# A change to a kernel

A Trainium2 kernel in raw Bass. Each change is traced through the code before it is run; then its result is given, and at the end why.

## The inputs

From the reference program:

~~~python
D_MODEL = 1024
BATCH = 1
SEQ = 256
DEPTH = 2
N_BRANCH = 5
BRANCH_W = D_MODEL // 4
HG_HEADS = 4
HG_DK = BRANCH_W // HG_HEADS
HG_CHUNK = 64
CONF_K = 31
SC_K = 3
AT_HEADS = 4
AT_KV_HEADS = 2
AT_HD = BRANCH_W // AT_HEADS
AT_BLOCK = 128
AT_WINDOW = 128
REL_BUCKETS = 32
REL_MAX_DIST = 128
MEM_LEN = 256
MEM_HEADS = 4
MEM_HD = BRANCH_W // MEM_HEADS
EPS = 1e-6
IN_COLS = (
    BRANCH_W, BRANCH_W, BRANCH_W, BRANCH_W, BRANCH_W,
    BRANCH_W, BRANCH_W, BRANCH_W,
    BRANCH_W, BRANCH_W, BRANCH_W, BRANCH_W,
    BRANCH_W, AT_KV_HEADS * AT_HD, AT_KV_HEADS * AT_HD, BRANCH_W,
    BRANCH_W, BRANCH_W,
)
IN_WIDTH = sum(IN_COLS)
F32 = jnp.float32
HEAD_DIM = 64
ROPE_THETA = 10000.0
Q_BLOCK = 128
LN_EPS = 1e-5
NSA_HEADS = 8
NSA_KV_HEADS = 2
NSA_GROUP = NSA_HEADS // NSA_KV_HEADS
CMP_BLOCK = 32
CMP_STRIDE = 16
CMP_HIDDEN = 2 * HEAD_DIM
SLC_BLOCK = 64
SLC_TOPN = 16
WINDOW = 512
FORCE_BONUS = 1.0e4
MOBA_HEADS = 8
MOBA_BLOCK = 256
MOBA_TOPK = 3
SB_HEADS = 16
def setup_inputs(seed=0):
    out = dict(first_inputs(seed))
    for name, value in second_inputs(seed + 1).items():
        if name != "x":
            out[name + "_2"] = value
    return out
def setup_inputs(seed=0):
    import zlib
    import numpy as np
    out = dict(_drawn_inputs(seed))
    spreads = {}
    factors = {'conf_ln_b': 4.198,
     'attn_sink': 50.099,
     'mem_norm': 4.721,
     'nsa_cmp_pos_k_2': 64.0,
     'nsa_cmp_pos_v_2': 42.163,
     'moe_b_grp_2': 21.747,
     'moe_b_rt_2': 25.899,
     'hg_lb_logits': 2.794,
     'conf_dw_b': 4.245,
     'conf_ln_g': 3.189,
     'hg_onorm': 2.695,
     'rel_bias': 3.022}
    for name, (base, spread) in spreads.items():
        noise = np.random.default_rng([zlib.crc32(name.encode()), seed]).standard_normal(out[name].shape)
        drawn = base * np.exp(spread * noise) if base else spread * noise
        out[name] = jnp.asarray(drawn.astype(out[name].dtype))
    for name, factor in factors.items():
        out[name] = (out[name] * factor).astype(out[name].dtype)
    return out
~~~

## The kernel

This version passes the check below. Parts that the changes do not touch are left out, as marked.

~~~python
import math
from contextlib import ExitStack
import numpy as np
import concourse.bass as bass
from concourse import mybir
F32 = mybir.dt.float32
F32R = mybir.dt.float32r
I32 = mybir.dt.int32
U32 = mybir.dt.uint32
ALU = mybir.AluOpType
ACT = mybir.ActivationFunctionType
AX_X = mybir.AxisListType.X
P = 128
EPS = 1e-6
LN_EPS = 1e-5
NEG = -1.0e30
RING = 3
CW = 256
GSLOTS = 8
# ... lines 20 to 36 left out
def nth(seen, signal):
    seen[signal.name] = seen.get(signal.name, 0) + 1
    return seen[signal.name]
def build(nc, io, out_dram, stop=None):
    x_d, mem_d = io["x"], io["mem"]
    DEPTH, D = io["norm_pre"].shape
    S = x_d.shape[1]
    M = mem_d.shape[1]
    W = io["conf_ln_g"].shape[1]
    CONF_K, SC_K = io["conf_dw_w"].shape[1], io["sc_w"].shape[1]
    NBR = io["w_gate"].shape[1]
    AT_HEADS = io["attn_sink"].shape[1]
    REL_BUCKETS = io["rel_bias"].shape[0]
    T, KT, CT = S // P, D // P, W // P
    HD, HID_ = 64, io["moe_w_gate_2"].shape[3]
    HEADS = W // HD
    NCH = D // CW
    assert S == M == 256 and D == 1024 and W == CW == 256 and DEPTH == 2
    ALPHA = float((2 * DEPTH) ** 0.25)
    flat2 = lambda a: a.rearrange("p c n -> p (c n)")
    ctx = ExitStack()
    with ctx:
        sb = lambda name, shape, dt=F32: ctx.enter_context(nc.sbuf_tensor(name, shape, dt))
        sem = lambda name: ctx.enter_context(nc.semaphore(name))
        ring = sb("ring", [P, RING, KT * CW])
        X = sb("X", [P, T, D])
        wH, wL = (sb(name, [P, 2, KT * CW], F32R) for name in ("wH", "wL"))
        hH, hL = (sb(name, [P, KT, S], F32R) for name in ("hH", "hL"))
        SLOTS = 3 * P
# ... lines 66 to 72 left out
        gL, selR, _ = sb("gL", [P, KT, SLOTS], F32R), sb("selR", [P, T, SLOTS], F32R), sb("pad_m", [P, S])
# ... lines 74 to 76 left out
        gH, selT, _ = sb("gH", [P, KT, SLOTS], F32R), sb("selT", [P, 3, S], F32R), sb("pad_b", [P, S])
        YT, = beneath(("YT", [P, NBR, CT, S]))
        yR, _ = sb("yR", [P, 2, D], F32R), sb("pad_y", [P, 512])
# ... lines 80 to 84 left out
        L = sb("L", [P, 2, T, S])
# ... lines 86 to 94 left out
        gain = sb("gain", [P, 2, D])
# ... lines 96 to 98 left out
        small = sb("small", [P, 64])
        cst = sb("cst", [P, 8])
        sinkb = sb("sinkb", [P, DEPTH * AT_HEADS])
        rstd, mrstd = small[:, 4:6], small[:, 10:12]
        mx, negm, den, rden, esink = (small[:, 12 + 2 * i:14 + 2 * i] for i in range(5))
        XN = work[:, 0:2048].rearrange("p (t d) -> p t d", t=T)
# ... lines 105 to 125 left out
        banks = [ctx.enter_context(nc.psum_tensor(f"bank{i}", [P, 512], F32)) for i in range(8)]
# ... lines 127 to 133 left out
        NSA_H, KV = 8, 2
        MOBA_H, SB_H = 8, 16
# ... lines 136 to 143 left out
        VM = yflat[:, 0:1024].rearrange("p (t n) -> p t n", t=T)
# ... lines 145 to 169 left out
        bn = rt[:, 300:300 + T * NCH * 6].rearrange("p (t c n) -> p t c n", t=T, c=NCH)
        spare = flat2(L[:, 0])
        stat = small[:, 28:60]
        SQT = big[:, 0:2048]
        SKT = big[:, 2048:4096]
        SV_ = memflat.rearrange("p (t n) -> p t n", t=T)
# ... lines 176 to 197 left out
        ident_loaded, m_loaded, early_loaded, rel_loaded, small_loaded, gain_loaded, bias_loaded, sink_loaded, out_stored = map(
            sem, ("ident_loaded", "m_loaded", "early_loaded", "rel_loaded", "small_loaded", "gain_loaded", "bias_loaded", "sink_loaded", "out_stored"))
        consts_made, rstd_ready, normed, memL_ready, tanh_ready, fe_ready, lnf_ready = map(
# ... lines 201 to 203 left out
        x_ready, merged, max_ready, soft_exp, probs_ready, rel_stored, m_rstd, m_normed = map(
            sem, ("x_ready", "merged", "max_ready", "soft_exp", "probs_ready", "rel_stored", "m_rstd",
                  "m_normed"))
        cf_sq, cf_rstd, cf_n, cf_e, lb_exp, lb_in = map(
            sem, ("cf_sq", "cf_rstd", "cf_n", "cf_e", "lb_exp", "lb_in"))
        late_loaded, roped, trig_arg, trig_done, gelu_arg, gelu_tanh, gelu_done = map(
            sem, ("late_loaded", "roped", "trig_arg", "trig_done", "gelu_arg", "gelu_tanh", "gelu_done"))
        gelu_bias, ln_var, ln_rstd, cl_max, cl_exp, cl_ready, w_ready, sp_ln, sp_ready = map(
            sem, ("gelu_bias", "ln_var", "ln_rstd", "cl_max", "cl_exp", "cl_ready", "w_ready", "sp_ln",
                  "sp_ready"))
        rt_arg, rt_exp, rt_arg2, rt_exp2, combine_ready, g_tanh, h_ready = map(
            sem, ("rt_arg", "rt_exp", "rt_arg2", "rt_exp2", "combine_ready", "g_tanh", "h_ready"))
        split_ready, high_ready, out_split, rw_split, x_half, half_normed, gained_out, com_split = map(
            sem, ("split_ready", "high_ready", "out_split", "rw_split", "x_half", "half_normed", "gained_out", "com_split"))
        mask_made, summed, summed_high = map(sem, ("mask_made", "summed", "summed_high"))
        branch_loaded = [sem(f"branch{i}_loaded") for i in range(2)]
        ve_done, se_done, pool_done = map(sem, ("ve_done", "se_done", "pool_done"))
        uses = [0] * 8
        idle_banks = list(range(8))
        items = {}
        def open_bank(pe, key):
            b = idle_banks.pop(0)
            if uses[b]:
                pe.wait_ge(emptied[b], uses[b])
            uses[b] += 1
            items[key] = (b, uses[b])
            return banks[b]
        def fills(key):
            idle_banks.append(items[key][0])
            splits_by[key] = len(splits)
            return filled[items[key][0]], 1
        def filled_at(key):
            return filled[items[key][0]], items[key][1]
        def empties(key):
            return emptied[items[key][0]], 1
        def emptied_at(key):
            return emptied[items[key][0]], items[key][1]
        def own(signal):
            made[signal.name] = made.get(signal.name, 0) + 1
            return made[signal.name]
        chunks = []
        splits = []
        split_slot, split_prev, cast_by_scalar = [], [], []
# ... lines 247 to 252 stand in the diff
            return chunks[splits[split_no[name, l, i]]][1]
        def done_at(key):
            return ends[key] if key in ends else filled_at(key)
        def next_chunk(pe, parts, last_item):
            i = len(chunks)
            chunks.append((parts, last_item, None, CW))
            pe.wait_ge(*landed_at(i))
            return ring[:, i % RING, :]
        def split_tiles(slot):
            return (wH[:, slot, :], wL[:, slot, :]) if slot < 2 else (XHL[:, 0, :], XHL[:, 1, :])
        def next_split(pe, parts, last_item, width=CW, slots=(0, 1), scalar=False):
            n = len(splits)
            splits.append(len(chunks))
            chunks.append((parts, last_item, n, width))
            slot = min(slots, key=slot_order.index)
            slot_order.remove(slot)
            slot_order.append(slot)
            split_slot.append(slot)
            split_prev.append(slot_user[slot])
            cast_by_scalar.append(scalar)
            slot_user[slot] = last_item
            pe.wait_ge(split_ready, n + 1)
            return split_tiles(slot)
        def rows8(w, c0, n, at=0):
            return (at, n, w[:, c0:c0 + n].rearrange("(k p) n -> p k n", p=P))
# ... lines 278 to 287 left out
        rel_d = nc.dram_tensor("rel_spread", (AT_HEADS, P, 512), F32, kind="Internal")
        block = ctx.enter_context(nc.Block())
        AKV = 13
        BR_HG, BR_CF, BR_SC, BR_AT, BR_MEM = range(5)
        ORDER = (BR_SC, BR_HG, BR_MEM, BR_AT, BR_CF)
# ... lines 293 to 297 left out
        GATE_SEQ = [(n, j) for n in ORDER for j in range(NCH)]
        LEVELS = [128, 64, 32, 16, 8, 4, 2, 1, 0]
        ASTEPS = 2 * HEADS + 2
        TAPS = [(j, k) for j in range(CT) for k in range(CONF_K)]
        MEAN_AT, VAR_AT, CONF_AT = 7, 10, 12
        TAP_PLAN = [1] * (len(LEVELS) - 1) + [2] * ASTEPS
# ... lines 304 to 308 left out
        def out_key(i):
            kind, h = SOFT[i]
            return ("fo", h // 2 + (NSA_H // 2 if kind == "moba" else 0))
        last_soft = {out_key(i): i for i in range(len(SOFT))}
# ... lines 313 to 319 stand in the diff
        SEQ = [("S", 0), ("S", 1), ("D", 0), ("A", 0), ("A", 1), ("A", 2), ("D", 1), ("A", 3), ("B", 0), ("B", 1), ("D", 2),
               ("B", 2), ("B", 3), ("C", 0), ("C", 1), ("D", 3)]
        FIRST = dict(D=0, A=GE, B=2 * GE, C=3 * GE, S=N_EXP - 2)
# ... lines 323 to 332 left out
        n_x = 2 if stop == "block1" else 4 if stop == "moe0" else 2 + 2 * DEPTH
        @block.tensor
# ... lines 335 to 346 stand in the diff
                        if t == T - 1:
                            last.then_inc(*fills((tag, i)))
            def transposed(tag):
                return [emptied_at((tag, i)) for i in range(KT // 2)]
            def columns(key, parts, token_major=False, width=CW, arrivals=None, slots=(0, 1), scalar=False, mid=None):
                w_h, w_l = (a.rearrange("p (k n) -> p k n", k=KT) for a in next_split(eng, parts, key, width, slots, scalar))
                ps = open_bank(eng, key)
                for m in range(2):
                    for k in range(KT):
                        if arrivals and m == 0 and k * len(arrivals) % KT == 0:
                            eng.wait_ge(*arrivals[k * len(arrivals) // KT])
                        if token_major:
                            terms = [(h[:, k, m * P:(m + 1) * P], w[:, k, 0:width])
                                     for h, w in ((hH, w_h), (hH, w_l), (hL, w_h))]
                        else:
                            terms = [(w[:, k, m * P:(m + 1) * P], h[:, k, :])
                                     for w, h in ((w_h, hH), (w_h, hL), (w_l, hH))]
                        for i, (a, b) in enumerate(terms):
                            last = mm(ps[:, m * CW:m * CW + (width if token_major else S)], a, b,
                                      start=k == 0 and i == 0, stop=k == KT - 1 and i == 2)
# ... lines 367 to 372 stand in the diff
                for k in range(KT):
                    for i, (w, h) in enumerate(((w_h, hH), (w_h, hL), (w_l, hH))):
# ... lines 375 to 400 left out
            for l in range(DEPTH):
                transposes(("hT", l), XN, half_normed, normed)
                def project(key, arrivals=None):
                    w_in, w_kv, c0 = io["w_in"][l], io["w_mem_kv"][l], AKV * W
# ... lines 405 to 409 left out
                    elif key == "ak":
                        keys_values(("ak", l), ("av", l), [rows8(w_in, c0, W)])
                    else:
# ... lines 413 to 419 stand in the diff
                    both = [open_bank(eng, ("lev", l, i, par)) for par in range(2)]
                    for hh in range(2):
                        for q in range(2):
                            if LEVELS[i] == P:
                                s0, t0 = (P, 0) if q == 0 else (0, P)
# ... lines 425 to 530 left out
                for n in ORDER:
# ... lines 532 to 538 left out
                    for j in range(NCH):
# ... lines 540 to 556 left out
                        if g == VAR_AT:
# ... lines 558 to 560 left out
                            for j in range(CT):
# ... lines 562 to 570 stand in the diff
            HW_ = 2 * HD
# ... lines 572 to 574 left out
            o_km, o_vm = o_qm + MOBA_H * HD, o_qm + 2 * MOBA_H * HD
            def turned(i):
                if i == 0:
                    eng.wait_ge(late_loaded, 16 * n_late)
                eng.wait_ge(*emptied_at(("rope", i)))
# ... lines 580 to 588 stand in the diff
            def compress(c):
# ... lines 590 to 613 left out
            for i, c0 in ropes.items():
                if i in SHARED:
                    keys_values(("rope", i), ("v", i), [rows8(w_ab, c0, CW)])
                else:
                    columns(("rope", i), [rows8(w_ab, c0, CW)])
                turned(i - 1)
                if i in (5, 6):
# ... lines 621 to 630 stand in the diff
                ps = open_bank(eng, ("cl", par))
# ... lines 632 to 687 left out
            for i in range(0, len(SOFT) + 6, 2):
# ... lines 689 to 698 left out
                if 4 <= i < len(SOFT) + 4:
                    full_transpose(i - 4)
# ... lines 701 to 715 stand in the diff
                    if k % 2 == 0:
                        eng.wait_ge(*transposed(("mT", l))[k // 2])
                    for i, (a, b) in enumerate(((rwH, hH), (rwL, hH), (rwH, hL))):
# ... lines 719 to 723 left out
                acc = {}
# ... lines 725 to 928 left out
            moe(0)
# ... lines 930 to 941 stand in the diff
                    eng.wait_ge(*emptied_at(("sq", h // 4)))
# ... lines 943 to 951 left out
            def sb_cum(h):
                eng.wait_ge(sp_ready, nth(pe, sp_ready))
                sp = spb[h % 4]
                ps = open_bank(eng, ("sc2", h))
                mm(ps[:, 0:S], tri, sp[:, 0:S], start=True, stop=False)
                mm(ps[:, P:S], ones[:, :], sp[:, S:S + P], start=False, stop=True)
                mm(ps[:, S:S + P], tri, sp[:, S:S + P], start=True, stop=True).then_inc(*fills(("sc2", h)))
# ... lines 959 to 966 stand in the diff
                    for a in range(2):
                        last = mm(ps[a * HD:(a + 1) * HD, s * P:S], SV_[:, s, (h + a) * HD:(h + a + 1) * HD],
                                  sbw[(h + a) % 8][:, s * S:S + s * P], start=s == 0, stop=s == T - 1)
                last.then_inc(*fills(key))
            for i in range(0, SB_H + 4, 2):
                if i < SB_H:
                    sb_qk(i)
                if 2 <= i < SB_H + 2:
                    sb_cum(i - 2)
# ... lines 976 to 984 stand in the diff
            for t in range(T):
                sp.dma_start(X[:, t, :], x_d[0, t * P:(t + 1) * P, :]).then_inc(x_loaded[t], 16)
# ... lines 987 to 995 left out
            for i, (parts, _, _, _) in enumerate(chunks):
                if i >= RING:
                    _, last_item, n, _ = chunks[i - RING]
                    if n is None:
                        sp.wait_ge(*filled_at(last_item))
                    else:
                        sp.wait_ge(split_ready, n + 1)
                for at, n, src in parts:
                    if isinstance(src, tuple):
                        src = expert_rows(*src)
                    dst = ring[:, i % RING, :].rearrange("p (k n) -> p k n", k=src.shape[1])
# ... lines 1007 to 1016 stand in the diff
            g = nc.gpsimd
            for m, value in ((ones[:, :], 1.0), (meanW[:, :], 1.0 / W), (cst[:, 0:1], EPS), (cst[:, 1:2], 1.0),
                             (cst[:, 2:3], LN_EPS), (convs[:, :, :], 0.0), (scw[:, :, :], 0.0)):
# ... lines 1020 to 1030 left out
            for t in range(T):
                src = bass.AP(tensor=rel_d, offset=255 - P * t, ap=[[511, P], [P * 512, AT_HEADS], [1, S]])
                eng.dma_start(relb[:, :, t, :], src).then_inc(bias_loaded, 16)
            for l in range(DEPTH):
                if l:
                    eng.wait_ge(gained_out, NCH * l)
                eng.dma_start(gain[:, 0, :], io["norm_post"][l].partition_broadcast(P)).then_inc(gain_loaded, 16)
                for b, n in enumerate(ORDER):
                    if b < 2:
                        eng.wait_ge(*filled_at(("ho", l)))
                    else:
                        eng.wait_ge(*filled_at(("br", l, NCH * (b - 1) - 1)))
# ... lines 1043 to 1061 left out
                g.tensor_copy(KVc[c][:, KV, 0:CMP_BLOCK:2], PC[:, c, n_plain:n_plain + CMP_BLOCK // 2]).then_inc(pool_done, 1)
                eng.wait_ge(pool_done, own(pool_done))
            g.memset(GV, 0.0).then_inc(pads_made, 1)
            for i in range(2 * DEPTH):
                if i == 0:
                    eng.wait_ge(gained_out, NCH * DEPTH)
                else:
                    eng.wait_ge(x_ready, nth(po, x_ready))
                l, kind = i // 2, ("mix", "ffn")[i % 2]
                for a in range(2):
                    eng.dma_start(gain[:, a, :], io[f"ln_{kind}_{'gb'[a]}_2"][l].partition_broadcast(P))\
                        .then_inc(gain_loaded, 16)
        @block.scalar
        def _(eng):
            ac = {}
# ... lines 1077 to 1081 left out
            def rms_stats(src, dst, n, signal, at=0, arrives=lambda t: None):
                q, ln, r = (small[:, at + 2 * i:at + 2 * i + 2] for i in range(3))
                for t in range(T):
                    one = slice(t, t + 1)
# ... lines 1086 to 1092 left out
            def copy_out(key, dst, width=512, scale=1.0, part=P):
                eng.wait_ge(*filled_at(key))
                ps = banks[items[key][0]]
                act(dst, ps[0:part, 0:width], ACT.Copy, scale=scale).then_inc(*empties(key))
# ... lines 1097 to 1114 left out
            for l in range(DEPTH):
# ... lines 1116 to 1217 left out
                for i in range(ASTEPS):
                    if i < 2 * HEADS:
# ... lines 1220 to 1226 left out
                        for t in range(T):
                            ins = act(L[:, i % 2, t, :], src[:, t * S:(t + 1) * S], ACT.Exp, bias=negm[:, t:t + 1],
                                      accum_out=den[:, t:t + 1])
# ... lines 1230 to 1239 left out
                    if i == 1:
# ... lines 1241 to 1243 left out
                        act(KL[0], ps[:, :], ACT.Ln, bias=cst[:, 0:1]).then_inc(*empties(("hms", l)))
                        eng.wait_ge(*emptied_at(("hms", l)))
                        act(KL[0], KL[0], ACT.Exp, scale=-0.5).then_inc(h_rstd, 1)
# ... lines 1247 to 1259 stand in the diff
                act(QL[0][:, 0:S], ps[:, 0:S], ACT.Ln, bias=cst[:, 0:1]).then_inc(*empties(("cvar", l)))
                eng.wait_ge(*emptied_at(("cvar", l)))
                act(QL[0][:, 0:S], QL[0][:, 0:S], ACT.Exp, scale=-0.5).then_inc(cf_rstd, 1)
                eng.wait_ge(cf_rstd, own(cf_rstd))
                eng.wait_ge(cf_n, nth(ac, cf_n))
                act(QL[0], convc, ACT.Tanh, scale=0.5).then_inc(cf_e, 1)
# ... lines 1266 to 1306 stand in the diff
                    ps = banks[items[(tag, i)][0]]
                    act(flat2(hH[:, 2 * i:2 * i + 2, :]), ps[:, :], ACT.Copy).then_inc(high_ready, 1)
                    eng.wait_ge(high_ready, own(high_ready))
            eng.wait_ge(x_ready, nth(ac, x_ready))
            plain(("xT", 0))
            eng.wait_ge(pads_made, nth(ac, pads_made))
            eng.wait_ge(trig_arg, nth(ac, trig_arg))
# ... lines 1314 to 1347 left out
            for i in range(1, 9):
# ... lines 1349 to 1352 left out
                if i in SHARED:
                    eng.wait_ge(*filled_at(("v", i)))
                    ps = banks[items[("v", i)][0]]
                    act(VSW[:, :, (i - 3) * P:(i - 2) * P], ps[:, :].rearrange("p (t n) -> p t n", t=T)[:, :, 0:P],
                        ACT.Copy).then_inc(*empties(("v", i)))
                if i in (5, 6):
                    compressed(i - 5)
                if i == 7:
# ... lines 1361 to 1370 stand in the diff
                a = att[i % 4].rearrange("p (t n) -> p t n", t=T)
                ps = banks[items[("fq", i)][0]]
                for t in range(T):
                    n = (t + 1) * P
                    ins = act(a[:, t, 0:n], ps[:, t * S:t * S + n], ACT.Exp, bias=st[:, 2 + t:3 + t],
                              accum_out=st[:, 4 + t:5 + t])
# ... lines 1377 to 1389 left out
            def moe(l):
# ... lines 1391 to 1477 left out
                for e in range(2):
                    eng.wait_ge(h_ready, nth(ac, h_ready))
# ... lines 1480 to 1483 left out
            eng.wait_ge(x_ready, nth(ac, x_ready))
            plain(("xT", 1))
# ... lines 1486 to 1495 stand in the diff
                    eng.wait_ge(*emptied_at(("sc2", i - 3)))
                    a = sbw[(i - 3) % 8]
                    act(a, a, ACT.Exp).then_inc(w_ready, 1)
                    eng.wait_ge(w_ready, own(w_ready))
                if i < SB_H:
                    eng.wait_ge(*emptied_at(("sz2", i)))
                    sp = spb[i % 4]
# ... lines 1503 to 1515 left out
        def _(eng):
            ve = {}
            v = nc.vector
            tt, ts, stt = v.tensor_tensor, v.tensor_scalar, v.scalar_tensor_tensor
            def split_for(key, ahead=1):
                split_upto(min(len(splits), (splits_by[key] if key else 0) + ahead))
# ... lines 1522 to 1608 left out
            for l in range(DEPTH):
# ... lines 1610 to 1852 left out
                for g, (n, j) in enumerate(GATE_SEQ):
# ... lines 1854 to 1866 left out
                    first = n == ORDER[0]
                    stt(dst if first else tmp, gs, 1.0, ps[:, :], ALU.add, ALU.mult).then_inc(*empties(("br", l, g)))
                    split_for(("br", l, g))
                    eng.wait_ge(*emptied_at(("br", l, g)))
                    if not first:
                        done = summed if n == ORDER[-1] else ve_done
                        tt(dst, dst, tmp, ALU.add).then_inc(done, 1)
# ... lines 1874 to 1931 stand in the diff
            eng.wait_ge(ve_done, own(ve_done))
            v.tensor_copy(maskR[:, 1, :], causal).then_inc(mask_made, 1)
            eng.wait_ge(pads_made, nth(ve, pads_made))
# ... lines 1935 to 1937 left out
            ts(ang, ang, invf, None, ALU.mult).then_inc(ve_done, 1)
# ... lines 1939 to 1943 left out
            c1 = 6.28125
# ... lines 1945 to 2104 left out
            def moe(l):
# ... lines 2106 to 2290 left out
                layer_norm(ffn(l), 2 * l + 1)
            moe(0)
# ... lines 2293 to 2299 stand in the diff
                    split_for(("sc2", h))
# ... lines 2301 to 2356 left out
def packed(inputs):
    arrays = {name: np.ascontiguousarray(inputs[name]) for name in _INS}
    D, W = arrays["x"].shape[2], arrays["conf_ln_g"].shape[1]
    rows = []
# ... lines 2361 to 2374 left out
    HD, S, n_exp = arrays["hg_onorm"].shape[1], arrays["x"].shape[1], arrays["moe_w_gate_2"].shape[1]
# ... lines 2376 to 2378 left out
def kernel(**inputs):
# ... lines 2380 to 2382 left out
    arrays, io = {}, {}
    for name, a in packed(inputs).items():
        arrays[f"in_{name}"] = a
        io[name] = nc.dram_tensor(f"in_{name}", a.shape, mybir.dt.from_np(a.dtype), kind="ExternalInput").ap()
# ... lines 2387 to 2390 left out
~~~

## The check

Each version is built for the chip and then run in the instruction-level simulator with its race detector on. The run must end, and the outputs must be finite and agree with the reference within bounds. A version can fail by a data race, a semaphore race, a deadlock, NaN or inf, wrong values, a read of memory that it has not written, or a refusal by the build. The simulator fills memory that was never written with NaN and refuses most reads of bytes that still belong to an earlier tile. The race detector takes semaphore waits and drains, with what follows from them, as order. Queue order serves between TensorE's matmuls and transposes, except in the row-tile case below; on another engine it does not order a compute instruction's write after an earlier compute instruction's read, whatever the distance. It also counts as data races, when nothing orders them, two engines on one PSUM bank and 32-partition quadrant, reads included; two matmuls from different row tiles of one tiling mode into one bank and quadrant; and two Pool instructions in which different Q7 cores both read or both write the same 16 partitions, the cores being counted from each operand's start partition. A wait on an engine's compute instruction covers its earlier compute instructions. Most reads of SBUF or PSUM bytes last written under another tensor's name are refused, padding included.

## Change 1, to the kernel above

~~~diff
--- before.py
+++ after.py
@@ -247,6 +247,7 @@
         slot_user, slot_order = [None] * 3, [0, 1, 2]
         splits_by = {}
         ends = {}
+        gate_split, wide_split = {}, {}
         def landed_at(i):
             return landed[i % RING], 16 * sum(len(c[0]) for c in chunks[i % RING:i + 1:RING])
         def split_of(name, l, i):
@@ -313,7 +314,9 @@
         n_late = 4
         group_hot = rt[:, 72:80].rearrange("p (t g) -> p t g", t=T)
         SHARED = (0, 3, 4)
-        down_done, pads_made = map(sem, ("down_done", "pads_made"))
+        down_done, pads_made, part_done, x_part, half_squared = map(
+            sem, ("down_done", "pads_made", "part_done", "x_part", "half_squared"))
+        HALF = D // 2
         go_ready, ids_ready, mask_ready, sel_ready, xh_ready, xl_ready, act_high, s_tanh, hs_high, y_high, first_done, scattered = map(
             sem, ("go_ready", "ids_ready", "mask_ready", "sel_ready", "xh_ready", "xl_ready", "act_high", "s_tanh", "hs_high",
                   "y_high", "first_done", "scattered"))
@@ -335,12 +338,14 @@
         def _(eng):
             pe = {}
             mm = nc.tensor.matmul
-            def transposes(tag, src, first=None, second=None):
+            def transposes(tag, src, first=None, second=None, part=None):
                 open_ = [open_bank(eng, (tag, i)) for i in range(KT // 2)]
                 for t in range(T):
-                    if (first, second)[t] is not None:
-                        eng.wait_ge((first, second)[t], nth(pe, (first, second)[t]))
+                    if (first, part or second)[t] is not None:
+                        eng.wait_ge((first, part or second)[t], nth(pe, (first, part or second)[t]))
                     for i in range(KT // 2):
+                        if part is not None and t == T - 1 and i == KT // 4:
+                            eng.wait_ge(second, nth(pe, second))
                         for k in range(2):
                             last = nc.tensor.transpose(open_[i][:, k * S + t * P:k * S + (t + 1) * P],
                                                        src[:, t, (2 * i + k) * P:(2 * i + k + 1) * P], ident)
@@ -367,6 +372,32 @@
                     if m == 0 and mid is not None:
                         mid()
                 last.then_inc(*fills(key))
+            def wide(name, l, c, w, c0=0, arrivals=None, mid=None, scalar=()):
+                ps = {}
+                for part in range(2):
+                    ends_at = (name, l, c, T - 1) if part else (name, l, c, "part")
+                    rows = w[part * HALF:(part + 1) * HALF, c0 + c * 512:c0 + (c + 1) * 512]
+                    w_h, w_l = (a.rearrange("p (k n) -> p k n", k=KT // 2) for a in next_split(
+                        eng, [(0, None, rows.rearrange("(k p) n -> p k n", p=P))], ends_at, scalar=2 * c + part in scalar))
+                    wide_split[name, l, c, part] = len(splits) - 1
+                    for t in range(T):
+                        key = (name, l, c, t)
+                        if part == 0:
+                            ps[t] = open_bank(eng, key)
+                        for k in range(KT // 2):
+                            kk = part * KT // 2 + k
+                            if arrivals and t == 0 and kk * len(arrivals) % KT == 0:
+                                eng.wait_ge(*arrivals[kk * len(arrivals) // KT])
+                            for i, (a, b) in enumerate(((hH, w_h), (hH, w_l), (hL, w_h))):
+                                last = mm(ps[t][:, :], a[:, kk, t * P:(t + 1) * P], b[:, k, :], start=kk == 0 and i == 0,
+                                          stop=kk == KT - 1 and i == 2)
+                        if part:
+                            last.then_inc(*fills(key))
+                    if part == 0:
+                        last.then_inc(part_done, 1)
+                        ends[ends_at] = part_done, own(part_done)
+                        if mid is not None:
+                            mid()
             def keys_values(key_k, key_v, parts):
                 w_h, w_l = (a.rearrange("p (k n) -> p k n", k=KT) for a in next_split(eng, parts, key_v))
                 ps = open_bank(eng, key_k)
@@ -413,7 +444,8 @@
                         columns((key, l), [rows8(w_in, COL[key] * W, W)], key == "hi", arrivals=arrivals)
                 def gate(g):
                     n, j = GATE_SEQ[g]
-                    columns(("gate", l, g), [rows8(io["w_gate"][l, n], j * CW, CW)])
+                    columns(("gate", l, g), [rows8(io["w_gate"][l, n], j * CW, CW)], scalar=g >= GSLOTS + 2)
+                    gate_split[l, g] = len(splits) - 1
                 def level(i):
                     eng.wait_ge(level_ops, nth(pe, level_ops))
                     K_, Q_ = KL[i % 2], QL[i % 2]
@@ -562,9 +594,9 @@
                                 last = mm(ps[:, 0:S], meanW[:, :], QL[0][:, j * S:(j + 1) * S], start=j == 0,
                                           stop=j == CT - 1)
                             last.then_inc(*fills(key))
-                for j in range(NCH):
-                    columns(("out", l, j), [rows8(io["w_out"][l], j * CW, CW)], True,
-                            arrivals=[(merged, nth(pe, merged)) for _ in range(NCH)] if j == 0 else None)
+                for c in range(2):
+                    wide("out", l, c, io["w_out"][l], scalar=(1, 2, 3),
+                         arrivals=[(merged, nth(pe, merged)) for _ in range(NCH)] if c == 0 else None)
             if stop == "block1":
                 return
             w_ab = io["ab_w_in_2"][0]
@@ -580,9 +612,9 @@
                 ps = open_bank(eng, ("rot", i))
                 n = S if i in SHARED else 2 * S
                 mm(ps[:, 0:n], rot, raw[i % 2][:, 0:n], start=True, stop=True).then_inc(*fills(("rot", i)))
-            eng.wait_ge(x_ready, nth(pe, x_ready))
-            eng.wait_ge(x_half, nth(pe, x_half))
-            transposes(("xT", 0), X, x_half, x_ready)
+            for done in (x_half, x_part, x_ready):
+                eng.wait_ge(done, nth(pe, done))
+            transposes(("xT", 0), X, x_half, x_ready, x_part)
             columns(("rope", 0), [rows8(w_ab, o_kc, CW)], arrivals=transposed(("xT", 0)))
             columns("ga", [rows8(w_ab, o_ga, 3 * NSA_H)], True, 3 * NSA_H)
             ropes = {1: 0, 2: CW, 3: o_ks, 4: o_kw, 5: o_qm, 6: o_qm + CW, 7: o_km, 8: o_km + CW}
@@ -621,10 +653,7 @@
                     compress(i - 5)
                 elif i in (7, 8):
                     second_layer(i - 7)
-            for c in range(2):
-                columns(("vm", c), [rows8(w_ab, o_vm + c * CW, CW)], True)
-                if c == 0:
-                    turned(len(ropes))
+            wide("vm", 0, 0, w_ab, o_vm, mid=lambda: turned(len(ropes)))
             eng.wait_ge(*emptied_at("kcc"))
             eng.wait_ge(roped, len(ropes) + 1)
             for par in range(2):
@@ -701,15 +730,14 @@
                     full_transpose(i - 3)
                 if i == 6:
                     eng.wait_ge(*emptied_at("pct"))
-                    eng.wait_ge(*emptied_at(("vm", 1)))
+                    eng.wait_ge(*emptied_at(("vm", 0, 0, T - 1)))
                     eng.wait_ge(*emptied_at("vcc"))
                 if i >= 6:
                     full_pv(i - 6)
-            for j in range(NCH):
-                columns(("mix", 0, j), [rows8(io["ab_w_out_2"][0], j * CW, CW)], True,
-                        arrivals=[emptied_at(("fo", i)) for i in range(KT)] if j == 0 else None)
+            for c in range(2):
+                wide("mix", 0, c, io["ab_w_out_2"][0], arrivals=[emptied_at(("fo", i)) for i in range(KT)] if c == 0 else None)
             def moe(l):
-                transposes(("mT", l), X, x_half, x_ready)
+                transposes(("mT", l), X, x_half, x_ready, x_part)
                 eng.wait_ge(rw_split, nth(pe, rw_split))
                 ps = open_bank(eng, ("lg", l))
                 for k in range(KT):
@@ -930,12 +958,12 @@
             if stop == "moe0":
                 return
             w_sb = io["sb_w_in_2"][0]
-            transposes(("xT", 1), X, x_half, x_ready)
+            transposes(("xT", 1), X, x_half, x_ready, x_part)
             for c in range(NCH):
                 columns(("sq", c), [rows8(w_sb, c * CW, CW)], arrivals=transposed(("xT", 1)) if c == 0 else None)
                 columns(("sk", c), [rows8(w_sb, D + c * CW, CW)])
-            for c in range(NCH):
-                columns(("sv2", c), [rows8(w_sb, 2 * D + c * CW, CW)], True)
+            for c in range(2):
+                wide("sv2", 0, c, w_sb, 2 * D)
             def sb_qk(h):
                 ct = h // 2
                 if h % 4 == 0:
@@ -959,8 +987,9 @@
             def sb_pv(h):
                 for a in range(2):
                     eng.wait_ge(w_ready, nth(pe, w_ready))
-                if h % 4 == 0:
-                    eng.wait_ge(*emptied_at(("sv2", h // 4)))
+                if h % 8 == 0:
+                    for t in range(T):
+                        eng.wait_ge(*emptied_at(("sv2", 0, h // 8, t)))
                 key = ("so", h // 2)
                 ps = open_bank(eng, key)
                 for s in range(T):
@@ -976,9 +1005,8 @@
                     sb_cum(i - 1)
                 if i >= 4:
                     sb_pv(i - 4)
-            for j in range(NCH):
-                columns(("mix", 1, j), [rows8(io["sb_w_out_2"][0], j * CW, CW)], True,
-                        arrivals=[(out_split, 2 * i + 2) for i in range(KT // 2)] if j == 0 else None)
+            for c in range(2):
+                wide("mix", 1, c, io["sb_w_out_2"][0], arrivals=[(out_split, i + 1) for i in range(KT)] if c == 0 else None)
             moe(1)
         @block.sync
         def _(sp):
@@ -1007,10 +1035,13 @@
                     if n is not None:
                         dst = dst[:, :, at:at + n]
                     sp.dma_start(dst, src).then_inc(landed[i % RING], 16)
-            for t in range(T):
-                sp.wait_ge((x_half, x_ready)[t], n_x)
-                sp.dma_start(out_dram[0, t * P:(t + 1) * P, :], X[:, t, :]).then_inc(out_stored, 16)
-            sp.wait_ge(out_stored, 16 * T)
+            sp.wait_ge(x_half, n_x)
+            sp.dma_start(out_dram[0, 0:P, :], X[:, 0, :]).then_inc(out_stored, 16)
+            sp.wait_ge(x_part, n_x)
+            sp.dma_start(out_dram[0, P:S, 0:HALF], X[:, 1, 0:HALF]).then_inc(out_stored, 16)
+            sp.wait_ge(x_ready, n_x)
+            sp.dma_start(out_dram[0, P:S, HALF:], X[:, 1, HALF:]).then_inc(out_stored, 16)
+            sp.wait_ge(out_stored, 48)
         @block.gpsimd
         def _(eng):
             po = {}
@@ -1247,13 +1278,23 @@
                         eng.wait_ge(h_rstd, own(h_rstd))
                     if 1 <= i < 2 * HEADS + 1:
                         copy_out(("pt", l, i - 1), PT[:, (i - 1) % 2].rearrange("p s n -> p (s n)"))
+                def gate_high(g):
+                    if g >= len(GATE_SEQ):
+                        return
+                    n = gate_split[l, g]
+                    eng.wait_ge(*landed_at(splits[n]))
+                    eng.wait_ge(*done_at(split_prev[n]))
+                    act(split_tiles(split_slot[n])[0], ring[:, splits[n] % RING, :], ACT.Copy).then_inc(act_high, 1)
+                    eng.wait_ge(act_high, own(act_high))
                 for g in range(GSLOTS, GSLOTS + MEAN_AT):
                     gate(g)
+                    gate_high(g + 2)
                 eng.wait_ge(*emptied_at(("cmean", l)))
                 act(QL[0], convc, ACT.Square).then_inc(cf_sq, 1)
                 eng.wait_ge(cf_sq, own(cf_sq))
                 for g in range(GSLOTS + MEAN_AT, GSLOTS + VAR_AT):
                     gate(g)
+                    gate_high(g + 2)
                 load_table(LN_EXP)
                 eng.wait_ge(*filled_at(("cvar", l)))
                 ps = banks[items[("cvar", l)][0]]
@@ -1266,41 +1307,51 @@
                 eng.wait_ge(cf_e, own(cf_e))
                 for g in range(GSLOTS + VAR_AT, len(GATE_SEQ)):
                     gate(g)
+                    gate_high(g + 2)
+                def wide_high(name, l, c, part):
+                    n = wide_split[name, l, c, part]
+                    eng.wait_ge(*landed_at(splits[n]))
+                    eng.wait_ge(*done_at(split_prev[n]))
+                    act(split_tiles(split_slot[n])[0], ring[:, splits[n] % RING, :], ACT.Copy).then_inc(act_high, 1)
+                    eng.wait_ge(act_high, own(act_high))
+                wide_high("out", l, 0, 1)
                 for j in range(NCH):
                     eng.wait_ge(summed, nth(ac, summed))
                     act(flat2(hH[:, 2 * j:2 * j + 2, :]), flat2(MT[:, 2 * j:2 * j + 2, :]), ACT.Copy).then_inc(summed_high, 1)
                     eng.wait_ge(summed_high, own(summed_high))
                 load_table(LN_EXP)
-                q8 = stat[:, 0:T * NCH].rearrange("p (t j) -> p t j", t=T)
+                wide_high("out", l, 1, 0)
+                squares = stat[:, 0:2 * T].rearrange("p (t c) -> p t c", t=T)
                 scrap = flat2(PT[:, 0])
-                for j in range(NCH):
-                    eng.wait_ge(*filled_at(("out", l, j)))
-                    ps = banks[items[("out", l, j)][0]]
-                    eng.wait_ge(gained_out, nth(ac, gained_out))
+                for c in range(2):
                     for t in range(T):
-                        ins = act(scrap[:, 0:CW], ps[:, t * CW:(t + 1) * CW], ACT.Square, scale=0.5,
-                                  accum_out=q8[:, t, j:j + 1])
-                        if t < T - 1:
-                            ins.then_inc(se_done, 1)
-                            eng.wait_ge(se_done, own(se_done))
-                    ins.then_inc(*empties(("out", l, j)))
-                    eng.wait_ge(*emptied_at(("out", l, j)))
-                for t in range(T):
-                    act(scrap[:, 0:NCH], q8[:, t, :], ACT.Copy, accum_out=small[:, t:t + 1]).then_inc(se_done, 1)
-                    eng.wait_ge(se_done, own(se_done))
-                act(small[:, 2:4], small[:, 0:2], ACT.Ln, scale=1.0 / D, bias=cst[:, 0:1]).then_inc(se_done, 1)
-                eng.wait_ge(se_done, own(se_done))
-                act(rstd, small[:, 2:4], ACT.Exp, scale=-0.5).then_inc(rstd_ready, 1)
-                eng.wait_ge(rstd_ready, own(rstd_ready))
+                        key, one = ("out", l, c, t), slice(t, t + 1)
+                        eng.wait_ge(*filled_at(key))
+                        squared = (half_squared, se_done)[c]
+                        act(scrap, banks[items[key][0]][:, :], ACT.Square, scale=0.5,
+                            accum_out=squares[:, t, c:c + 1]).then_inc(squared, 1)
+                        eng.wait_ge(squared, own(squared))
+                        if c == 0:
+                            continue
+                        eng.wait_ge(*emptied_at(("out", l, 0, t)))
+                        eng.wait_ge(gained_out, NCH * l + 2 + t + 1)
+                        act(small[:, 2 + t:3 + t], squares[:, t, 1:2], ACT.Ln, scale=1.0 / D,
+                            bias=stat[:, 12 + t:13 + t]).then_inc(*empties(key))
+                        eng.wait_ge(*emptied_at(key))
+                        act(rstd[:, one], small[:, 2 + t:3 + t], ACT.Exp, scale=-0.5).then_inc(rstd_ready, 1)
+                        eng.wait_ge(rstd_ready, own(rstd_ready))
+                    if c == 0:
+                        wide_high("out", l, 1, 1)
             if stop == "block1":
                 return
             def ln_rsqrt():
                 load_table(LN_EXP)
-                eng.wait_ge(ln_var, nth(ac, ln_var))
-                act(stat[:, 8:10], stat[:, 5:8:2], ACT.Ln, bias=cst[:, 2:3]).then_inc(se_done, 1)
-                eng.wait_ge(se_done, own(se_done))
-                act(stat[:, 10:12], stat[:, 8:10], ACT.Exp, scale=-0.5).then_inc(ln_rstd, 1)
-                eng.wait_ge(ln_rstd, own(ln_rstd))
+                for t in range(T):
+                    eng.wait_ge(ln_var, nth(ac, ln_var))
+                    act(stat[:, 8 + t:9 + t], stat[:, 5 + 2 * t:6 + 2 * t], ACT.Ln, bias=cst[:, 2:3]).then_inc(se_done, 1)
+                    eng.wait_ge(se_done, own(se_done))
+                    act(stat[:, 10 + t:11 + t], stat[:, 8 + t:9 + t], ACT.Exp, scale=-0.5).then_inc(ln_rstd, 1)
+                    eng.wait_ge(ln_rstd, own(ln_rstd))
             def plain(tag):
                 for i in range(KT // 2):
                     eng.wait_ge(*filled_at((tag, i)))
@@ -1361,10 +1412,8 @@
                     copy_out("kcc", kcc, KV * NC_)
                 if i == 8:
                     spread_values()
-            for c in range(2):
-                eng.wait_ge(*filled_at(("vm", c)))
-                ps = banks[items[("vm", c)][0]]
-                act(VM[:, :, c * CW:(c + 1) * CW], ps[:, :].rearrange("p (t n) -> p t n", t=T), ACT.Copy).then_inc(*empties(("vm", c)))
+            for t in range(T):
+                copy_out(("vm", 0, 0, t), VM[:, t, :])
             def soft_exps(i):
                 eng.wait_ge(max_ready, nth(ac, max_ready))
                 st = stat[:, 8 * (i % 4):8 * (i % 4) + 8]
@@ -1486,10 +1535,9 @@
             for c in range(NCH):
                 copy_out(("sq", c), SQT[:, c * 512:(c + 1) * 512], scale=HD ** -0.5)
                 copy_out(("sk", c), SKT[:, c * 512:(c + 1) * 512])
-            for c in range(NCH):
-                eng.wait_ge(*filled_at(("sv2", c)))
-                ps = banks[items[("sv2", c)][0]]
-                act(SV_[:, :, c * CW:(c + 1) * CW], ps[:, :].rearrange("p (t n) -> p t n", t=T), ACT.Copy).then_inc(*empties(("sv2", c)))
+            for c in range(2):
+                for t in range(T):
+                    copy_out(("sv2", 0, c, t), SV_[:, t, c * 512:(c + 1) * 512])
             load_table(LN_EXP)
             for i in range(SB_H + 3):
                 if 3 <= i:
@@ -1874,58 +1922,54 @@
                         eng.wait_ge(done, own(done))
                     if n == ORDER[-1] and j:
                         merged_low(j - 1)
+                    if n == ORDER[-1] and j == 2:
+                        split_for(("br", l, len(GATE_SEQ) - 1), 2)
                 merged_low(NCH - 1)
-                for j in range(NCH):
-                    split_for(("out", l, j))
-                    eng.wait_ge(*filled_at(("out", l, j)))
-                    ps = banks[items[("out", l, j)][0]]
-                    if j == 0:
-                        eng.wait_ge(gain_loaded, 16 * (l + 1))
-                    ins = stt(XN[:, :, j * CW:(j + 1) * CW], ps[:, :].rearrange("p (t n) -> p t n", t=T), 0.5,
-                              gain[:, 0, j * CW:(j + 1) * CW].unsqueeze(1).to_broadcast([P, T, CW]), ALU.mult, ALU.mult)
-                    ins.then_inc(gained_out, 1)
-                    eng.wait_ge(gained_out, own(gained_out))
-                eng.wait_ge(rstd_ready, nth(ve, rstd_ready))
-                for t in range(T):
-                    done = (x_half, x_ready)[t]
-                    stt(X[:, t, :], XN[:, t, :], rstd[:, t:t + 1], X[:, t, :], ALU.mult, ALU.add).then_inc(done, 1)
-                    eng.wait_ge(done, own(done))
+                squares = stat[:, 0:2 * T].rearrange("p (t c) -> p t c", t=T)
+                eng.wait_ge(gain_loaded, 16 * (l + 1))
+                for c in range(2):
+                    cols = slice(c * 512, (c + 1) * 512)
+                    for t in range(T):
+                        key = ("out", l, c, t)
+                        split_for(key, 2 if (c, t) == (0, 1) else 1)
+                        eng.wait_ge(*filled_at(key))
+                        stt(XN[:, t, cols], banks[items[key][0]][:, :], 0.5, gain[:, 0, cols], ALU.mult, ALU.mult).then_inc(gained_out, 1)
+                        eng.wait_ge(gained_out, own(gained_out))
+                        if c == 0:
+                            eng.wait_ge(half_squared, nth(ve, half_squared))
+                            ts(stat[:, 12 + t:13 + t], squares[:, t, 0:1], 1.0 / D, EPS, ALU.mult, ALU.add).then_inc(*empties(key))
+                            eng.wait_ge(*emptied_at(key))
+                            continue
+                        eng.wait_ge(rstd_ready, nth(ve, rstd_ready))
+                        for d0, d1, done in ((0, D, x_half),) if t == 0 else ((0, HALF, x_part), (HALF, D, x_ready)):
+                            stt(X[:, t, d0:d1], XN[:, t, d0:d1], rstd[:, t:t + 1], X[:, t, d0:d1], ALU.mult, ALU.add).then_inc(done, 1)
+                            eng.wait_ge(done, own(done))
             if stop == "block1":
                 return
             def layer_norm(sources, n):
-                for key, t0, t1, c0, c1 in sources:
-                    split_for(key)
+                eng.wait_ge(gain_loaded, 16 * (DEPTH + 2 * (n + 1)))
+                for i, (key, t, c, ahead) in enumerate(sources):
+                    cols = slice(c * 512, (c + 1) * 512)
+                    split_for(key, ahead)
                     eng.wait_ge(*filled_at(key))
-                    ps = banks[items[key][0]]
-                    src = ps[:, :] if t1 - t0 == 1 else ps[:, :].rearrange("p (t n) -> p t n", t=T)
-                    a, b = (X[:, t0, c0:c1], XN[:, t0, c0:c1]) if t1 - t0 == 1 else (X[:, :, c0:c1], XN[:, :, c0:c1])
-                    stt(b, a, ALPHA, src, ALU.mult, ALU.add).then_inc(*empties(key))
-                    split_for(key)
+                    stt(XN[:, t, cols], X[:, t, cols], ALPHA, banks[items[key][0]][:, :], ALU.mult, ALU.add).then_inc(*empties(key))
                     eng.wait_ge(*emptied_at(key))
-                    for t in range(t0, t1):
-                        ins = v.bn_stats(bn[:, t, c0 // (c1 - c0), :], XN[:, t, c0:c1])
-                ins.then_inc(ve_done, 1)
-                eng.wait_ge(ve_done, own(ve_done))
-                for t in range(T):
-                    ins = v.bn_aggr(stat[:, 4 + 2 * t:6 + 2 * t], bn[:, t, 0:D // (c1 - c0), :])
-                    if t == 0:
-                        ins.then_inc(ve_done, 1)
-                        eng.wait_ge(ve_done, own(ve_done))
-                ins.then_inc(ln_var, 1)
-                eng.wait_ge(ln_var, own(ln_var))
-                eng.wait_ge(gain_loaded, 16 * (DEPTH + 2 * (n + 1)))
-                for t in range(T):
+                    v.bn_stats(bn[:, t, c, :], XN[:, t, cols]).then_inc(ve_done, 1)
+                    eng.wait_ge(ve_done, own(ve_done))
+                    if c == 0:
+                        continue
+                    v.bn_aggr(stat[:, 4 + 2 * t:6 + 2 * t], bn[:, t, 0:2, :]).then_inc(ln_var, 1)
+                    eng.wait_ge(ln_var, own(ln_var))
                     stt(XN[:, t, :], XN[:, t, :], stat[:, 4 + 2 * t:5 + 2 * t], gain[:, 0, :],
                         ALU.subtract, ALU.mult).then_inc(ve_done, 1)
                     eng.wait_ge(ve_done, own(ve_done))
-                    if t == 0:
-                        eng.wait_ge(ln_rstd, nth(ve, ln_rstd))
-                    done = (x_half, x_ready)[t]
-                    stt(X[:, t, :], XN[:, t, :], stat[:, 10 + t:11 + t], gain[:, 1, :], ALU.mult, ALU.add)\
-                        .then_inc(done, 1)
-                    eng.wait_ge(done, own(done))
-            mix = lambda l: [(("mix", l, j), 0, T, j * CW, (j + 1) * CW) for j in range(NCH)]
-            ffn = lambda l: [(("acc", l, t, h), t, t + 1, h * 512, (h + 1) * 512) for t in range(T) for h in range(2)]
+                    eng.wait_ge(ln_rstd, nth(ve, ln_rstd))
+                    for d0, d1, done in ((0, D, x_half),) if t == 0 else ((0, HALF, x_part), (HALF, D, x_ready)):
+                        stt(X[:, t, d0:d1], XN[:, t, d0:d1], stat[:, 10 + t:11 + t], gain[:, 1, d0:d1], ALU.mult, ALU.add)\
+                            .then_inc(done, 1)
+                        eng.wait_ge(done, own(done))
+            mix = lambda l: [(("mix", l, c, t), t, c, 2 if (c, t) == (0, 1) else 1) for c in range(2) for t in range(T)]
+            ffn = lambda l: [(("acc", l, t, c), t, c, 1) for t in range(T) for c in range(2)]
             low_parts(("xT", 0))
             split_for(("rope", 0))
             v.tensor_copy(maskR[:, 0, :], ident).then_inc(ve_done, 1)
@@ -2293,7 +2337,7 @@
             if stop == "moe0":
                 return
             low_parts(("xT", 1))
-            split_for(("sv2", NCH - 1))
+            split_for(("sv2", 0, 1, T - 1), 2)
             for i in range(SB_H + 3):
                 if i >= 3:
                     h = i - 3
~~~

### Trace

1. Hunks in order.
- Setup: adds the dicts `gate_split` and `wide_split`, the semaphores `part_done`, `x_part`, `half_squared`, and `HALF` = 512.
- `transposes`: waits `x_part` before the first half of token tile 1, and `second` from i = 2.
- `wide`: takes one 512-column strip as two chunks of 512 rows, over two PSUM banks (one per t).
- `gate`: gates 10 to 19 get their high cast from ScalarE through `act_high`.
- "out", "vm", "mix" and "sv2" move to `wide`, with their evacuations.
- SP: the final store becomes three DMAs, total 48.
- ScalarE: gains `gate_high`, `wide_high`, and a per-tile Square/Ln/Exp on "out". `ln_rsqrt` goes per t.
- VectorE: `split_for` with other aheads, "out" scaled per (c, t), `layer_norm` per (source, t), X written in halves.

2. Chunk size in `wide`. `rows` is [512, 512], rearranged with p=128 to [128, 4, 512], which is 2048 elements per partition. That equals `KT * CW` = 8·256. Its offset is 0 and its n is None, so the DMA skips the slicing. `w_h` viewed with k=4 is [P, 4, 512]. One matmul output is 512 fp32, one bank, within the limit of the Trainium skill's PSUM page. Shapes close.

3. Accumulation groups. For t=0, part 0 runs k 0..3 with start at kk=0. Part 1 runs kk 4..7 with stop at 7. t=1 has its own bank, so two groups stay open at once but in different banks. The first start clears only its own bank. This holds.

4. Slot reuse. Part 0 ends at key (name, l, c, "part"), recorded in `ends` as `part_done, own(part_done)`. The increment sits on part 0's last matmul, t=1. Part 1's slot ends at (name, l, c, 1), through `filled`. With slots (0, 1), strip 1 part 0 takes the slot of strip 0 part 0, and `done_at` finds `part_done`. Matmuls complete in order on TensorE, so the t=0 reads are covered.

5. Could the splits deadlock? Let N be the splits through the last gate. At j == 2 of the last branch VectorE asks for N+2, "out" (0,0) and (0,1). The second is a ScalarE cast made by `wide_high("out", l, 0, 1)`, before ScalarE's first `summed` wait and after its gates. In layer 0 gate 19 would need slot 19 % 8 = 3 if the left-out `gate` uses GSLOTS slots, and branch step 11 is finished by then. `splits_by` at ("out", l, 0, 0) is N+2, so ahead 1 asks N+3, matched by `wide_high(…, 1, 0)` after the summed loop. At (0, 1), ahead 2 asks N+4, matched by `wide_high(…, 1, 1)` after both strip-0 squares. ScalarE's strip-0 squares wait only on `filled_at(key)`. No cycle shows in the printed lines; the split body itself is left out.

6. Gate casts. `gate_high(g + 2)` for g = 8..17 gives 10..19, and 20 and 21 return. PE marks `g >= GSLOTS + 2` = 10. Ten each. Its slot's previous user is expected to be gate g, filled already. The order of cast increments matches split order.

7. Who may read an "out" bank, and when? The removed ScalarE code had `eng.wait_ge(gained_out, nth(ac, gained_out))` before its Square, so VectorE's read came first. The new ScalarE code is
`eng.wait_ge(*filled_at(key))`, then `act(scrap, banks[items[key][0]][:, :], ACT.Square, ...)`, and the count on `gained_out` comes after it, only for c = 1.
VectorE does `eng.wait_ge(*filled_at(key))`, then `stt(XN[:, t, cols], banks[items[key][0]][:, :], 0.5, ...)`, and waits `half_squared` after that read. Does something else order the two reads?

8. Run it with l = 0.
- (c, t) = (0, 0): before its `stt`, VectorE runs `split_for(key, 1)`, which waits for the cast of `wide_high(…, 1, 0)`. That cast precedes ScalarE's Square, so it says nothing about the Square's completion. Both engines then pass on the same `filled` value. Unordered.
- (0, 1): ahead 2 makes VectorE wait for `wide_high(…, 1, 1)`, after both squares and their own waits. Ordered, if the left-out split body waits on `act_high`.
- (1, 0): ScalarE's Square follows `wide_high(…, 1, 1)` and filled (1, 0). VectorE follows its own (0, 1) work and the same filled value. Neither waits on the other. ScalarE's wait on `gained_out` ≥ 4·0+2+0+1 = 3 guards only the Ln. Unordered.
- (1, 1): ScalarE has passed `gained_out` ≥ 3, which covers VectorE's earlier `stt` only. VectorE has passed `rstd_ready` for t=0, before ScalarE's second Square. Unordered.
All 128 partitions are read by both, so every quadrant of the bank is shared. The PSUM page states that ScalarE-read with VectorE-read on one bank and quadrant collides, and the check counts reads. This is a fault on three of the four tiles in each layer.

9. The statistic exchange. `squares[:, t, 0:1]` is written by Square and read by `ts` after `half_squared`. `stat[:, 12 + t]` is read as bias after `emptied_at(("out", l, 0, t))`. `scrap` is 512 wide, and each Square waits on its own increment. `gained_out` counts 4 per layer, matching `NCH * l` and the Pool waits. Sound.

10. `layer_norm`. `mix` lists (0,0), (0,1), (1,0), (1,1). bn entries are 0:2, with c as index, and each `bn_stats` now waits on its own increment. The `ln_var` and `ln_rstd` pairs advance once per t on both engines. Only VectorE reads the "mix" banks, then frees them. No conflict here.

11. Final store and X. `x_part` and `x_ready` each reach 6 with `n_x` = 6: two from the block-1 layers and four norms. Three DMAs give 48. "rope" transposes consume two counts of each semaphore: one in the explicit loop and one in `transposes`, as DEPTH 2 needs.

12. "vm" and "sv2". `copy_out` of 512 columns into `VM[:, t, :]` matches the 1024 floats of `yflat`. `sb_pv` waits both t at h = 0 and 8, where the head columns cross 512. These hold.

13. Weighing. The shapes, counts and slot hand-overs close, and no cycle appears in the printed code. The lost order between ScalarE's Square and VectorE's `stt` on the same "out" bank depends on no schedule: no wait connects them. It is met in layer 0, at tile (0, 0), before later stages. Left-out split and gate bodies could hide another fault, but they cannot order these reads after the cast. The forecast is a PSUM bank conflict reported as a data race.

Verdict before the run: it fails with a data race (chance of passing: 4 in 100).

### Result

The version failed with a data race.

~~~text
PsumBankConflict: PSUM bank conflict (core 0): Activation READ(bank2) and the earlier DVE READ(bank2) both use PSUM bank 2, partitions 0-31, and nothing orders them: the earlier instruction is DVE instruction #353 and engine Activation is only synchronized with DVE instructions through #351.
Prior Instruction I-13590 : DVE TensorScalarPtr wait:S[bank2_filled]>=15 out=[dt.float32@work_set:[[4096, 128], [1, 512]]] in=[dt.float32@bank2_set:[[512, 128], [1, 512]], 0.5, dt.float32@gain_set:[[2048, 128], [1, 512]]] op0=AluOpType.mult reverse0=False op1=AluOpType.mult reverse1=False apply_transpose=False is_tensor_scalar_addr=False is_scalar_tensor_tensor=True is_tensor_tensor_scan=False negate_second_output=False  update:S[gained_out]++1
Current Instruction I-11140 : ACT Activation wait:S[bank2_filled]>=15 out=[dt.float32@PT_set:[[1024, 128], [1, 512]], dt.float32@small_set+28:[[64, 128], [1, 1]]] in=[dt.float32@bank2_set:[[512, 128], [1, 512]], 0, 0.5, 0] func=ActivationFunctionType.Square  update:S[half_squared]++1
~~~

## Trying a fix

Step 8 found this fault. ACT's Square, instruction I-11140, and DVE's `stt`, I-13590 (#353), both read bank2 after the same `bank2_filled` >= 15. ACT is synchronized only through #351. Moving `gained_out` before Square requires moving VectorE's ahead-2 `split_for` after its read, or tile (0, 1) deadlocks.

~~~diff
--- before.py
+++ after.py
@@ -1328,4 +1328,5 @@
                         key, one = ("out", l, c, t), slice(t, t + 1)
                         eng.wait_ge(*filled_at(key))
+                        eng.wait_ge(gained_out, NCH * l + 2 * c + t + 1)
                         squared = (half_squared, se_done)[c]
                         act(scrap, banks[items[key][0]][:, :], ACT.Square, scale=0.5,
@@ -1335,5 +1336,4 @@
                             continue
                         eng.wait_ge(*emptied_at(("out", l, 0, t)))
-                        eng.wait_ge(gained_out, NCH * l + 2 + t + 1)
                         act(small[:, 2 + t:3 + t], squares[:, t, 1:2], ACT.Ln, scale=1.0 / D,
                             bias=stat[:, 12 + t:13 + t]).then_inc(*empties(key))
@@ -1932,8 +1932,8 @@
                     for t in range(T):
                         key = ("out", l, c, t)
-                        split_for(key, 2 if (c, t) == (0, 1) else 1)
                         eng.wait_ge(*filled_at(key))
                         stt(XN[:, t, cols], banks[items[key][0]][:, :], 0.5, gain[:, 0, cols], ALU.mult, ALU.mult).then_inc(gained_out, 1)
                         eng.wait_ge(gained_out, own(gained_out))
+                        split_for(key, 2 if (c, t) == (0, 1) else 1)
                         if c == 0:
                             eng.wait_ge(half_squared, nth(ve, half_squared))
~~~

The target `NCH * l + 2 * c + t + 1` numbers VectorE's reads as it issues them, so all four Squares of each layer follow their `stt`. At (0, 1) VectorE now raises `gained_out` before it asks for the cast that `wide_high("out", l, 1, 1)` makes after both Squares, so no cycle forms. Strip 0 fills without that later split. No semaphore total changes. The main risk is a later fault in left-out code that this stop hid; passing is more likely than not. Chance of passing: 72 in 100.

The patched version passed the check.

The run confirms that the added order, with `split_for` moved, ends without a race or deadlock; the patched version was not run on a chip. It puts VectorE's read before the Square at all four tiles, which cures the fault at (0, 0), (1, 0) and (1, 1) and turns round the order that step 8 found at (0, 1). It keeps the strips. It gives up the request for the next split ahead of VectorE's read. "requires" is too strong: `wide_high("out", l, 1, 1)` could instead move ahead of ScalarE's (0, 1) wait. The predicted deadlock rests on the left-out split body; no run tested either move alone.

## Why change 1 failed

The deciding rule comes from the Trainium skill's PSUM page and the check: two engines may not access one bank and quadrant at once, reads included. A shared `filled` count lets both start and orders neither.

Before the change, `eng.wait_ge(gained_out, nth(ac, gained_out))` stood ahead of the Square, so VectorE read first.

The PSUM page measured ScalarE-read against VectorE-read on trn2: `PSUM_COLLISION` and mostly wrong data. A chip is harmed when the reads overlap; this kernel was not run on one.

The trace in hindsight. The forecast before the first run was right. Steps 7 and 8 decided it. The message bears out tile (0, 0). The same gap at (1, 0) and (1, 1) follows from the code, but the failing run stopped before it could show them. Step 5, step 6 and the ordered case (0, 1) in step 8 rested on left-out split or gate bodies. The patched version passed with the same `wide_high` calls and aheads, though VectorE's `split_for` for "out" now comes after its read; it shows no deadlock in that order.

To carry over. When two engines use the same PSUM bank and quadrant, check for each tile that one engine's access waits for the other's to finish, reads included, and not only for the same `filled` count; a wait placed after both accesses does not order them.
